# A change to a kernel

A Trainium2 kernel in Tile. Each change is traced through the code before it is run; then its result is given, and at the end why.

## The inputs

From the reference program:

~~~python
D_MODEL = 1024
BATCH = 1
SEQ = 1024
DEPTH = 1
N_META = 16
ATT_HEAD_DIM = 64
ATT_HEADS = D_MODEL // 128
ATT_WIDTH = ATT_HEADS * ATT_HEAD_DIM
Q_BLOCK = 128
SSM_WIDTH = D_MODEL // 2
SSM_GROUP_CH = 16
SSM_GROUPS = SSM_WIDTH // SSM_GROUP_CH
SSM_STATE = 64
DT_MIN = 0.001
DT_MAX = 0.1
IN_COLS = 3 * ATT_WIDTH + SSM_WIDTH + 2 * D_MODEL
MOE_GROUPS = 4
EXPERTS_PER_GROUP = 8
N_EXPERTS = MOE_GROUPS * EXPERTS_PER_GROUP
INNER_TOP_K = 2
EXPERT_FF = D_MODEL // 2
MOE_BLOCK = 128
RMS_EPS = 1e-6
NEG_BIG = -1e30
kernel_name = "hybrid_stickbreak_s5_hmoe_block"
_drawn_inputs = setup_inputs
def setup_inputs(seed: int = 0) -> dict:
    key = jax.random.key(seed)
    ks = jax.random.split(key, 32)
    nrm = jax.random.normal
    f32 = jnp.float32
    D, G, P, C, S = D_MODEL, SSM_GROUPS, SSM_STATE, SSM_GROUP_CH, SSM_WIDTH
    lam_im0 = math.pi * jnp.arange(P, dtype=f32)
    return {
        "x": nrm(ks[0], (BATCH, SEQ, D), f32),
        "meta_tokens": nrm(ks[1], (N_META, D), f32),
        "norm_mix_g": 1.0 + 0.01 * nrm(ks[2], (DEPTH, D), f32),
        "w_in": nrm(ks[3], (DEPTH, D, IN_COLS), f32) * D ** -0.5,
        "ssm_lambda_re": -0.5 + 0.01 * nrm(ks[4], (DEPTH, G, P), f32),
        "ssm_lambda_im": lam_im0 + 0.01 * nrm(ks[5], (DEPTH, G, P), f32),
        "ssm_log_dt": jax.random.uniform(ks[6], (DEPTH, G), f32, math.log(DT_MIN), math.log(DT_MAX)),
        "ssm_b_re": nrm(ks[7], (DEPTH, G, P, C), f32) * (2 * C) ** -0.5,
        "ssm_b_im": nrm(ks[8], (DEPTH, G, P, C), f32) * (2 * C) ** -0.5,
        "ssm_c_re": nrm(ks[9], (DEPTH, G, C, P), f32) * P ** -0.5,
        "ssm_c_im": nrm(ks[10], (DEPTH, G, C, P), f32) * P ** -0.5,
        "ssm_d": nrm(ks[11], (DEPTH, S), f32),
        "ssm_glu_w": nrm(ks[12], (DEPTH, S, S), f32) * S ** -0.5,
        "ssm_glu_b": 0.01 * nrm(ks[13], (DEPTH, S), f32),
        "w_branch_attn": nrm(ks[14], (DEPTH, ATT_WIDTH, D), f32) * ATT_WIDTH ** -0.5,
        "w_branch_ssm": nrm(ks[15], (DEPTH, S, D), f32) * S ** -0.5,
        "w_out": nrm(ks[16], (DEPTH, D, D), f32) * D ** -0.5,
        "norm_ffn_g": 1.0 + 0.01 * nrm(ks[17], (DEPTH, D), f32),
        "router_group_w": nrm(ks[18], (DEPTH, D, MOE_GROUPS), f32) * D ** -0.5,
        "router_group_b": 0.01 * nrm(ks[19], (DEPTH, MOE_GROUPS), f32),
        "router_expert_w": nrm(ks[20], (DEPTH, D, N_EXPERTS), f32) * D ** -0.5,
        "router_expert_b": 0.01 * nrm(ks[21], (DEPTH, N_EXPERTS), f32),
        "expert_w1": nrm(ks[22], (DEPTH, N_EXPERTS, D, EXPERT_FF), f32) * D ** -0.5,
        "expert_w3": nrm(ks[23], (DEPTH, N_EXPERTS, D, EXPERT_FF), f32) * D ** -0.5,
        "expert_w2": nrm(ks[24], (DEPTH, N_EXPERTS, EXPERT_FF, D), f32) * EXPERT_FF ** -0.5,
        "norm_final_g": 1.0 + 0.01 * nrm(ks[25], (D,), f32),
    }
def setup_inputs(seed=0):
    import zlib
    import numpy as np
    out = dict(_drawn_inputs(seed))
    spreads = {}
    factors = {'meta_tokens': 4.266,
     'norm_mix_g': 3.888,
     'ssm_lambda_re': 8.0,
     'ssm_glu_b': 7.956,
     'norm_ffn_g': 2.861,
     'router_group_b': 3.491,
     'router_expert_b': 4.307,
     'norm_final_g': 5.606}
    for name, (base, spread) in spreads.items():
        noise = np.random.default_rng([zlib.crc32(name.encode()), seed]).standard_normal(out[name].shape)
        drawn = base * np.exp(spread * noise) if base else spread * noise
        out[name] = jnp.asarray(drawn.astype(out[name].dtype))
    for name, factor in factors.items():
        out[name] = (out[name] * factor).astype(out[name].dtype)
    return out
~~~

## The kernel

This version passes the check below. Parts that the changes do not touch are left out, as marked.

~~~python
import math
from itertools import chain, islice
from contextlib import ExitStack
import numpy as np
import concourse.bass as bass
import concourse.tile as tile
from concourse import mybir
from concourse._compat import with_exitstack
from concourse.masks import make_identity
F32 = mybir.dt.float32
F32R = mybir.dt.float32r
BF = mybir.dt.bfloat16
I32 = mybir.dt.int32
AF = mybir.ActivationFunctionType
OP = mybir.AluOpType
PSUM = bass.MemoryType.PSUM
DRAM = bass.MemoryType.DRAM
D = 1024
S = 1024
NM = 16
L = S + NM
NT = S // 128
KD = D // 128
HD = 64
G = 32
CH = 16
T = 8
NCH = L // T
NE = 32
FF = 512
EPS = 1e-6
BIG = 1.0e30
RN = 12582912.0
OOB = 1 << 24
SSM_STEPS = 24
MR = 6
CH3 = ((0, 352), (352, 696), (696, 1040))
CHV = ((0, 272), (272, 656), (656, 1040))
CH2 = ((NM, NM + 512), (NM + 512, L))
def _f(ap):
    return ap.bitcast(F32)
def weave(main, fill, n_main, n_fill):
    done = 0
    for k in range(n_main):
        next(main, None)
        while done * n_main < (k + 1) * n_fill:
            next(fill, None)
            done += 1
def drain(*gens):
    for g in gens:
        for _ in g:
            pass
@with_exitstack
def tile_block(ctx, tc, i, out):
    nc = tc.nc
    V, A, P = nc.vector, nc.scalar, nc.gpsimd
    def pool(c, name, bufs=1, side=None, **kw):
        return c.enter_context(tc.tile_pool(name=name, bufs=bufs, side=side, reuse_waits="tile", **kw))
    def bcast(src, n):
        return bass.AP(tensor=src.tensor, offset=src.offset, ap=[[0, 128], [1, n]])
    con = pool(ctx, "con")
    dr = pool(ctx, "dr", space=DRAM)
    ident = con.tile([128, 128], F32, name="ident")
    make_identity(nc, ident)
    u_d = dr.tile([512, T, NCH], F32, name="u_d")
    y_d = dr.tile([512, T, 128], F32, name="y_d")
    attn_d = dr.tile([512, S], F32, name="attn_d")
    gate_d = dr.tile([2 * D, S], F32, name="gate_d")
    h2_d = dr.tile([S, D], F32, name="h2_d")
    hn_d = dr.tile([S, D], F32, name="hn_d")
    tab_d = dr.tile([1024, NE * 4], I32, name="tab_d")
    ye_d = dr.tile([2 * S, D], F32, name="ye_d")
    def split(h, l, src, heng=None, leng=None):
        (A if heng is None else heng).copy(h, src)
        (V if leng is None else leng).tensor_sub(l, src, _f(h))
    def rstd(p, r, ss, part=None):
        n, w = ss.shape
        a = p.tile([128, w], F32, name=f"rs_a{w}")[:n]
        b = p.tile([128, w], F32, name=f"rs_b{w}")[:n]
        t = p.tile([128, w], I32, name=f"rs_t{w}")[:n]
# ... lines 81 to 88 left out
    def scale(other, dst, x, r, g):
        if other:
            A.activation(dst, x, AF.Copy, scale=r)
            P.tensor_mul(dst, dst, g)
        else:
            V.scalar_tensor_tensor(dst, x, r, g, op0=OP.mult, op1=OP.mult)
    def mm3(ps, wh, wl, xh, xl, first, last):
        nc.tensor.matmul(ps, lhsT=wh, rhs=xh, start=first, stop=False)
        nc.tensor.matmul(ps, lhsT=wh, rhs=xl, start=False, stop=False)
        nc.tensor.matmul(ps, lhsT=wl, rhs=xh, start=False, stop=last)
    with ExitStack() as ca:
# ... lines 100 to 102 left out
        def load_w(srcs, pl=wp, bufs=2):
            r = wp.tile([128, 8, 128], F32, name="wr", bufs=2)
            k0 = 0
            for s in srcs:
                n = s.shape[1]
                nc.sync.dma_start(r[:, k0:k0 + n, :], s)
                k0 += n
            h = pl.tile([128, 8, 128], F32R, name="wh", bufs=bufs)
            l = pl.tile([128, 8, 128], F32R, name="wl", bufs=bufs)
            split(h[:, :k0], l[:, :k0], r[:, :k0])
            return h, l
        win = i["w_in"].rearrange("(k p) c -> p k c", p=128)
        gb = con.tile([128, 4], F32, name="glb")
        ei = con.tile([128, 128], I32, name="ei")
        with ExitStack() as cx:
            xp = pool(cx, "xp", side="right")
            xh = xp.tile([128, KD, L], F32R, name="xh")
            xl = xp.tile([128, KD, L], F32R, name="xl")
            gp = pool(cx, "gp", bufs=2, side="right")
            def proj(col, chunks, evac):
                h, l = load_w([win[:, :, col:col + 128]])
                for n0, n1 in chunks:
                    t = ps.tile([128, 512], F32, name="mm", bufs=2)
                    for k in range(KD):
                        mm3(t[:, :n1 - n0], h[:, k, :], l[:, k, :], xh[:, k, n0:n1], xl[:, k, n0:n1], k == 0, k == KD - 1)
                    evac(t, n0, n1)
                    yield
            def gates(ms):
                for m in ms:
                    def ev_g(t, n0, n1):
                        gt = gp.tile([128, 512], F32, name="gt")
                        A.activation(gt, t, AF.Sigmoid)
                        nc.sync.dma_start(gate_d[m * 128:m * 128 + 128, n0 - NM:n1 - NM], gt)
                    yield from proj(2048 + m * 128, CH2, ev_g)
            gen = gates(range(16))
            with ExitStack() as c2:
                par = pool(c2, "par")
                with ExitStack() as c1:
                    p = pool(c1, "n1", bufs=2)
                    g = p.tile([128, D], F32, name="g", bufs=1)
                    def norms(lu, mark):
                        ss = p.tile([128, NT + 1], F32, name="ss", bufs=1)
                        r = p.tile([128, NT + 1], F32, name="rr", bufs=1)
                        V.memset(ss, 1.0)
                        for t0, t1 in ((0, 2), (2, 5), (5, 9)):
                            xs = {}
                            for t in range(t0, t1):
                                n = 128 if t else NM
                                x = xs[t] = p.tile([128, D], F32, name="x", bufs=6)
# ... lines 152 to 154 left out
                                sq = p.tile([128, D], BF, name="sq", bufs=1)
# ... lines 156 to 158 left out
                            for t in range(t0, t1):
                                n, c0 = (128, NM + (t - 1) * 128) if t else (NM, 0)
                                xn = p.tile([128, D], F32, name="xn", bufs=2)
                                scale(t % 3, xn[:n], xs[t][:n], r[:n, t:t + 1], g[:n])
                                for hf in range(2):
                                    tp = ps.tile([128, 4, 128], F32, name="tr", bufs=3)
# ... lines 165 to 172 left out
                    def load_u():
                        for b in range(4):
                            U.append(load_w([win[:, :, 1536 + b * 128:1664 + b * 128]], p, UB))
                            ut.append(p.tile([128, T, NCH], F32, name="ut", bufs=4))
                            yield
                    def ssm_in():
                        for n0, n1 in CHV:
                            for b in range(4):
                                t = ps.tile([128, 512], F32, name="mm", bufs=2)
                                for k in range(KD):
                                    mm3(t[:, :n1 - n0], U[b][0][:, k, :], U[b][1][:, k, :], xh[:, k, n0:n1], xl[:, k, n0:n1],
                                        k == 0, k == KD - 1)
                                A.copy(ut[b][:, :, n0 // T:n1 // T], t[:, :n1 - n0].rearrange("p (c t) -> p t c", t=T))
                                if n1 == L:
                                    nc.sync.dma_start(u_d[b * 128:b * 128 + 128], ut[b])
                                yield
                    prep, U, ut, mark = {}, [], [], []
                    UB, PRE = 4, 0
# ... lines 191 to 220 left out
        with ExitStack() as c4:
            c5 = ExitStack()
            p = pool(c5, "br", side="right")
            ah, al, sh, sl = (p.tile([128, 4, S], F32R, name=n) for n in ("ah", "al", "sh", "sl"))
            with ExitStack() as c6:
# ... lines 226 to 228 left out
                def loads():
                    for k in range(3):
                        for q in range(2):
                            a = at.tile([128, 512], F32, name="y", bufs=2)
                            c = slice(q * 512, q * 512 + 512)
                            nc.sync.dma_start(a, attn_d[k * 128:k * 128 + 128, c])
                            split(ah[:, k, c], al[:, k, c], a)
                            yield
# ... lines 237 to 241 left out
            M = [[[mp.tile([128, 4, 512], F32R, name=n, bufs=b) for _ in range(2)]
# ... lines 243 to 245 left out
            W = [None, None]
            def load_wo(hf):
                W[hf] = [[wop[hf].tile([128, 4, 512], F32R, name="w", bufs=4) for _ in range(2)] for _ in range(2)]
                for q in range(4):
                    h, l = W[hf][q // 2]
                    r = wp.tile([128, 2, 512], F32, name="wr", bufs=2)
                    nc.sync.dma_start(r, wo[:, 2 * q:2 * q + 2, hf * 512:hf * 512 + 512])
                    split(h[:, q % 2 * 2:q % 2 * 2 + 2], l[:, q % 2 * 2:q % 2 * 2 + 2], r)
                    yield
# ... lines 255 to 258 left out
            for m in range(KD):
                h, l = load_w([wb[:, :, m * 128:m * 128 + 128], wa[:, :, m * 128:m * 128 + 128]])
                T2 = []
                for q in range(2):
                    c = slice(q * 512, q * 512 + 512)
                    t = ps.tile([128, 512], F32, name="qk", bufs=2)
# ... lines 265 to 267 left out
                for q in range(2):
                    c = slice(q * 512, q * 512 + 512)
                    ga = p.tile([128, 512], F32, name="ga")
                    gb = p.tile([128, 512], F32, name="gb")
# ... lines 272 to 274 left out
                    t = ps.tile([128, 512], F32, name="mm", bufs=2)
# ... lines 276 to 290 left out
def ssm_prep(tc, p, i, bcast, out):
    nc = tc.nc
    V, A, P = nc.vector, nc.scalar, nc.gpsimd
    def W(name, shape=(128, G), dt=F32, bufs=1):
        return p.tile(list(shape), dt, name=name, bufs=bufs)
# ... lines 296 to 303 left out
    def rnd(o, x, scale):
        V.tensor_scalar(o, x, scale, RN, op0=OP.mult, op1=OP.add)
        V.tensor_scalar(o, o, -RN, None, op0=OP.add)
# ... lines 307 to 408 left out
    def b16(t):
        return t[:, :, None].to_broadcast([128, G, CH])
# ... lines 411 to 420 left out
def ssm(tc, p, ps, ident, u_d, y_d, prep):
    nc = tc.nc
    V, A, P = nc.vector, nc.scalar, nc.gpsimd
    c, s, Lr, Li, d8, BA, BB, C1, C2, sg, nsg, dd = (
        prep[n] for n in ("c", "s", "Lr", "Li", "d8", "BA", "BB", "C1", "C2", "sg", "nsg", "dd"))
    def W(name, shape=(128, G), dt=F32, bufs=1):
        return p.tile(list(shape), dt, name=name, bufs=bufs)
    N = NCH - 1
    for blk in range(4):
        gs = slice(8 * blk, 8 * blk + 8)
        def bj(t, n):
            return t[:, gs, None, :].to_broadcast([128, 8, n, CH])
        def lj(t, n, rev=False):
            v = t[:, 0:n, gs]
            if rev:
                v = v[:, ::-1, :]
            return v.rearrange("p j g -> p g j")[:, :, :, None].to_broadcast([128, 8, n, CH])
        yield
        RC, RS = W("RC", (128, 8, N), bufs=2), W("RS", (128, 8, N), bufs=2)
# ... lines 440 to 465 left out
        E = W("E", (128, 8, 128), bufs=2)
        for g0 in (0, 4):
            tp = ps.tile([128, 4, 128], F32, name="tr", bufs=3)
# ... lines 469 to 471 left out
        KP = W("KP", (CH, 8, 2, 128))
        P.memset(KP[:, :, 0], 0.0)
        for g0 in (0, 4):
            tp = ps.tile([128, 4, 128], F32, name="tr", bufs=3)
# ... lines 476 to 482 left out
        M = W("M", (128, 8, 128), bufs=2)
# ... lines 484 to 487 left out
        U = W("U", (128, 8, NCH), bufs=2)
# ... lines 489 to 493 left out
        for g0, g1 in ((0, 3), (3, 6), (6, 8)):
            bp = ps.tile([128, 3, N], F32, name="qk", bufs=2)
# ... lines 496 to 511 left out
        Y = W("Y", (128, 8, 128), bufs=1)
        for h in range(2):
            yp = ps.tile([128, 512], F32, name="qk", bufs=2).rearrange("p (a b) -> p a b", a=4)
# ... lines 515 to 528 left out
def glu(tc, p, ps, i, load_w, mm3, split, gb, y_d, sh, sl):
    nc = tc.nc
    V, A, P = nc.vector, nc.scalar, nc.gpsimd
    yh = p.tile([128, 4, S], F32R, name="yh", bufs=1)
    yl = p.tile([128, 4, S], F32R, name="yl", bufs=1)
    yd = y_d.rearrange("f t c -> f (t c)")
    def load(k, q):
        y = p.tile([128, 512], F32, name="y", bufs=2)
        nc.sync.dma_start(y, yd[k * 128:k * 128 + 128, q * 512:q * 512 + 512])
        return y
# ... lines 539 to 544 left out
    for m in range(4):
        h, l = load_w([wg[:, :, m * 128:m * 128 + 128]])
        for q in range(2):
            y = load(m, q)
            t = ps.tile([128, 512], F32, name="mm", bufs=2)
# ... lines 550 to 552 left out
            sg = p.tile([128, 512], F32, name="sg", bufs=1)
# ... lines 554 to 558 left out
def att_proj(tc, p, pq, ps, proj, ident, hp, st):
    nc = tc.nc
    V, A, P = nc.vector, nc.scalar, nc.gpsimd
    if True:
        qs = [pq.tile([128, S], F32R, name="qs", bufs=2) for _ in range(2)]
        k1 = [pq.tile([128, L], F32R, name="kh", bufs=2) for _ in range(2)]
        k2 = [pq.tile([128, L], F32R, name="kl", bufs=2) for _ in range(2)]
        def ev_q(t, n0, n1):
            n, m = n1 - n0, n0 - NM
            for e in range(2):
                a, b = slice(64 * e, 64 * e + 64), slice(64 - 64 * e, 128 - 64 * e)
                A.copy(qs[e][a, m:m + n], t[a, :n])
                V.tensor_sub(qs[e][b, m:m + n], t[a, :n], _f(qs[e][a, m:m + n]))
        def ev_k(t, n0, n1):
            n = n1 - n0
            for e in range(2):
                a, b = slice(64 * e, 64 * e + 64), slice(64 - 64 * e, 128 - 64 * e)
                A.copy(k1[e][a, n0:n1], t[a, :n])
                A.copy(k1[e][b, n0:n1], t[a, :n])
                V.tensor_sub(k2[e][a, n0:n1], t[a, :n], _f(k1[e][a, n0:n1]))
                V.tensor_sub(k2[e][b, n0:n1], t[a, :n], _f(k1[e][a, n0:n1]))
        Vt = pq.tile([128, 9, 2, 2, HD], F32R, name="V", bufs=1)
        def ev_v(t, n0, n1):
            vf = p.tile([128, 384], F32, name="vf")
            A.copy(vf[:, :n1 - n0], t[:, :n1 - n0])
            tp = ps.tile([128, 4, 2, HD], F32, name="tr", bufs=3)
# ... lines 585 to 599 left out
def att_pair(tc, p, ps, ident, hp, st, attn_d, ah=None, al=None):
    nc = tc.nc
    V, A, P = nc.vector, nc.scalar, nc.gpsimd
    qs, k1, k2, Vt = st[hp]
    if True:
        for e in range(2):
            for j in range(4):
                wts = []
                for qi in (2 * j, 2 * j + 1):
                    W = NM + 128 * (qi + 1)
                    be = p.tile([128, L], F32, name="be", bufs=4)
                    pr = p.tile([128, L], F32, name="pr", bufs=2)
                    nch = (W + 511) // 512
                    step = -(-W // nch // 8) * 8
                    for c0 in range(0, W, step):
                        c1 = min(W, c0 + step)
                        z = ps.tile([128, 512], F32, name="qk", bufs=2)
                        q = qs[e][:, qi * 128:qi * 128 + 128]
                        nc.tensor.matmul(z[:, :c1 - c0], lhsT=q, rhs=k1[e][:, c0:c1], start=True, stop=False)
                        nc.tensor.matmul(z[:, :c1 - c0], lhsT=q, rhs=k2[e][:, c0:c1], start=False, stop=True)
                        A.activation(be[:, c0:c1], z[:, :c1 - c0], AF.Sigmoid, scale=HD ** -0.5)
                    P.affine_select(out=be[:, W - 128:W], in_=be[:, W - 128:W], pattern=[[-1, 128]], base=0,
                                    channel_multiplier=1, compare_op=OP.is_gt, fill=0.0)
                    V.tensor_scalar(pr[:, :W], be[:, :W], -1.0, 1.0, op0=OP.mult, op1=OP.add)
                    rv = pr[:, :W][:, ::-1]
                    V.tensor_tensor_scan(rv, rv, rv, 1.0, op0=OP.mult, op1=OP.bypass)
                    P.tensor_mul(be[:, :W - 1], be[:, :W - 1], pr[:, 1:W])
                    wts.append(be)
                po = ps.tile([128, 512], F32, name="pv", bufs=1)[:, :256]
                q1 = 2 * j + 1
                items = [(8, 2)] + [(kt, 2) for kt in range(q1)] + [(q1, 1)]
                for b0 in range(0, len(items), 2):
                    blk = items[b0:b0 + 2]
                    tp = ps.tile([128, 2, 2, 128], F32, name="tr", bufs=3)
                    wh = p.tile([128, 2, 2, 128], F32R, name="wth", bufs=3)
                    wl = p.tile([128, 2, 2, 128], F32R, name="wtl", bufs=3)
                    for s, (kt, nq) in enumerate(blk):
                        n = 128 if kt < 8 else NM
                        c0 = NM + kt * 128 if kt < 8 else 0
                        for q in range(2 - nq, 2):
                            nc.tensor.transpose(tp[:n, s, q], wts[q][:, c0:c0 + n], ident)
                    reg = [(128 if kt < 8 else NM, s, 2 - nq) for s, (kt, nq) in enumerate(blk)]
                    if len(reg) == 2 and reg[0][0] == 128 and reg[1][2] == 0:
                        reg = [(128, slice(0, 2), slice(0, 2))]
                    else:
                        reg = [(n, slice(s, s + 1), slice(a, 2)) for n, s, a in reg]
                    for n, s, q in reg:
                        A.copy(wh[:n, s, q], tp[:n, s, q])
                        V.tensor_sub(wl[:n, s, q], tp[:n, s, q], _f(wh[:n, s, q]))
                    for s, (kt, nq) in enumerate(blk):
                        n = 128 if kt < 8 else NM
                        for r, t in enumerate((wh, wl)):
                            nc.tensor.matmul(po[:, (2 - nq) * 128:256], lhsT=Vt[:n, kt, e].rearrange("p a b -> p (a b)"),
                                             rhs=t[:n, s, 2 - nq:2].rearrange("p a b -> p (a b)"),
                                             start=(b0 + s == 0 and r == 0), stop=(b0 + s == len(items) - 1 and r == 1),
                                             skip_group_check=True)
                c = slice(j * 256, j * 256 + 256)
                if ah is None:
                    ao = p.tile([64, 256], F32, name="ao")
                    A.copy(ao, po[64:128, :])
                    V.tensor_add(ao, po[0:64, :], ao)
                    nc.sync.dma_start(attn_d[(2 * hp + e) * 64:(2 * hp + e) * 64 + 64, c], ao)
                else:
                    r, o = slice(64 * e, 64 * e + 64), slice(64 - 64 * e, 128 - 64 * e)
                    ao = p.tile([128, 256], F32, name="ao2", bufs=1)
                    A.copy(ao[o], po[64:128, :])
                    V.tensor_add(ao[o], po[0:64, :], ao[o])
                    A.copy(ah[r, hp, c], ao[o])
                    V.tensor_sub(al[r, hp, c], ao[o], _f(ah[r, hp, c]))
                yield
def out_proj(tc, c4, pool, ps, i, ident, M, W, h2_d, hn_d, tab_d, rstd, scale, split, bcast, con):
    nc = tc.nc
    V, A, P = nc.vector, nc.scalar, nc.gpsimd
    p = pool(c4, "op", bufs=2)
    tri = con.tile([128, 128], BF, name="tri")
    ones = con.tile([128, 128], BF, name="ones")
    V.memset(ones, 1.0)
    P.affine_select(out=tri, in_=ones, pattern=[[1, 128]], base=0, channel_multiplier=-1, compare_op=OP.is_gt, fill=0.0)
    ie = con.tile([128, NE], F32, name="ie")
    P.iota(ie, pattern=[[1, NE]], base=-64, channel_multiplier=0, allow_small_or_imprecise_dtypes=True)
    eg = con.tile([128, 4, 8], F32, name="eg")
    P.iota(eg, pattern=[[1, 4], [0, 8]], base=-64, channel_multiplier=0, allow_small_or_imprecise_dtypes=True)
    tokf = con.tile([128, NT], F32, name="tokf")
    P.iota(tokf, pattern=[[128, NT]], base=0, channel_multiplier=1, allow_small_or_imprecise_dtypes=True)
    pay = con.tile([128, NT, 2, 4], I32, name="pay")
    P.iota(pay, pattern=[[128, NT], [0, 2], [0, 4]], base=0, channel_multiplier=1)
    rb = con.tile([128, 36], F32, name="rb")
    nc.scalar.dma_start(rb, bcast(i["router_b"], 36))
    rw = con.tile([128, KD, 36], F32, name="rw")
    nc.scalar.dma_start(rw, i["router_w"].rearrange("(k p) c -> p k c", p=128))
    gc = con.tile([128, KD], F32, name="gc")
    nc.scalar.dma_start(gc, i["norm_ffn_gc"])
    V.tensor_mul(rw, rw, gc[:, :, None].to_broadcast([128, KD, 36]))
    g2 = p.tile([128, D], F32, name="g2", bufs=1)
    nc.scalar.dma_start(g2, bcast(i["norm_ffn_g"], D))
    OH = con.tile([128, NT, NE], BF, name="OH")
    puts = []
    for t in range(NT):
        ts = slice(t * 128, t * 128 + 128)
        h2 = p.tile([128, D], F32, name="h2")
        nc.sync.dma_start(h2, i["x"][ts, :])
        c = slice(t % 4 * 128, t % 4 * 128 + 128)
        ss = p.tile([128, 2], F32, name="ss")
        r = p.tile([128, 1], F32, name="rs_r")
        sq = p.tile([128, D], F32, name="hn")
        lp = ps.tile([128, 512], F32, name="pv", bufs=1)
        for hf in range(2):
            cs = slice(hf * 512, hf * 512 + 512)
            o = ps.tile([128, 512], F32, name="mm", bufs=2)
            for k in range(KD):
                h, l = (x[:, k % 4] for x in W[hf][k // 4])
                mh, ml = (x[:, k % 4, c] for x in M[t // 4][k // 4])
                nc.tensor.matmul(o, lhsT=mh, rhs=h, start=(k == 0), stop=False)
                nc.tensor.matmul(o, lhsT=mh, rhs=l, start=False, stop=False)
                nc.tensor.matmul(o, lhsT=ml, rhs=h, start=False, stop=(k == KD - 1))
            V.tensor_add(h2[:, cs], h2[:, cs], o)
            A.activation(sq[:, cs], h2[:, cs], AF.Square, accum_out=ss[:, hf:hf + 1])
            tp = ps.tile([128, 4, 128], F32, name="tr", bufs=3)
            for k in range(4):
                nc.tensor.transpose(tp[:, k], h2[:, (hf * 4 + k) * 128:(hf * 4 + k) * 128 + 128], ident)
            hT = p.tile([128, 4, 128], F32, name="hT", bufs=2)
            A.copy(hT, tp)
            for k in range(4):
                nc.tensor.matmul(lp[:, :36], lhsT=hT[:, k], rhs=rw[:, hf * 4 + k], start=(hf + k == 0), stop=(hf * k == 3))
            if hf == 0:
                V.tensor_scalar(ss[:, 0:1], ss[:, 0:1], 1.0 / D, EPS, op0=OP.mult, op1=OP.add)
        rstd(p, r, ss[:, 1:2], ss[:, 0:1])
        hold = route(nc, tc, p, ps, t, lp, r, rb, ie, eg, tri, ones, OH, tokf, pay, tab_d, puts)
        nc.sync.dma_start(h2_d[ts, :], h2)
        scale(1, sq, h2, r, g2)
        nc.sync.dma_start(hn_d[ts, :], sq)
    tab = con.tile([128, NE, 4], I32, name="tab")
    got = nc.sync.dma_start(tab, tab_d[0:128].rearrange("p (e w) -> p e w", w=4))
    lp = ps.tile([128, 512], F32, name="qk", bufs=2)
    for t in range(NT):
        nc.tensor.matmul(lp[:, :NE], lhsT=ones, rhs=OH[:, t], start=(t == 0), stop=(t == NT - 1))
    ov = con.tile([128, NE], F32, name="ov")
    cum = con.tile([128, NE], F32, name="cum")
    one = con.tile([128, NE], F32, name="one")
    nov = con.tile([128, 1], I32, name="nov")
    V.memset(one, 1.0)
    V.tensor_scalar(ov, lp[:, :NE], 1.0 / 128, -1.0 / 128 - 127.0 / 256, op0=OP.mult, op1=OP.add)
    V.tensor_scalar(ov, ov, RN, None, op0=OP.add)
    V.tensor_scalar(ov, ov, -RN, 0.0, op0=OP.add, op1=OP.max)
    V.tensor_tensor_scan(cum, one, ov, 0.0, op0=OP.mult, op1=OP.add)
    tk = con.tile([128, NE], F32, name="tk")
    with tc.issue_after(V.tensor_copy(tk, tab[:, :, 0]).ins):
        V.tensor_copy(nov, cum[:, NE - 1:NE])
    return dict(tab=tab, ov=ov, cum=cum, nov=nov, tk=tk, hold=hold, got=got.ins)
def route(nc, tc, p, ps, t, lp, r, rb, ie, eg, tri, ones, OH, tokf, pay, tab_d, puts):
    V, A, P = nc.vector, nc.scalar, nc.gpsimd
    X = mybir.AxisListType.X
    def w(name, n, dt=F32):
        return p.tile([128, n], dt, name=name)
    lg = w("lg", 36)
    V.scalar_tensor_tensor(lg, lp[:, :36], r, rb, op0=OP.mult, op1=OP.add)
    gl, el = lg[:, 0:4], lg[:, 4:36]
    mx, c = w("mx", 4), w("c_", 4)
    cd, em, oh1, oh2, pf = w("cd", NE), w("em", NE), w("oh1", NE), w("oh2", NE), w("pf", NE)
    def first_max(vals, n, m, c):
        V.tensor_reduce(m, vals, axis=X, op=OP.max)
        V.scalar_tensor_tensor(cd[:, :n], vals, m, ie[:, :n], op0=OP.is_equal, op1=OP.mult)
        V.tensor_reduce(c, cd[:, :n], axis=X, op=OP.min)
    first_max(gl, 4, mx[:, 0:1], c[:, 0:1])
    V.tensor_scalar(em, eg.rearrange("p a b -> p (a b)"), c[:, 0:1], -BIG, op0=OP.not_equal, op1=OP.mult)
    V.tensor_add(em, em, el)
    first_max(em, NE, mx[:, 1:2], c[:, 1:2])
    V.tensor_scalar(oh1, ie, c[:, 1:2], None, op0=OP.is_equal)
    V.scalar_tensor_tensor(em, oh1, -4 * BIG, em, op0=OP.mult, op1=OP.add)
    first_max(em, NE, mx[:, 2:3], c[:, 2:3])
    V.tensor_scalar(oh2, ie, c[:, 2:3], None, op0=OP.is_equal)
    V.tensor_add(OH[:, t], oh1, oh2)
    rp = ps.tile([128, 512], F32, name="qk", bufs=2)
    for s in range(t):
        nc.tensor.matmul(rp[:, :NE], lhsT=ones, rhs=OH[:, s], start=(s == 0), stop=False)
    nc.tensor.matmul(rp[:, :NE], lhsT=tri, rhs=OH[:, t], start=(t == 0), stop=True)
    V.tensor_scalar(c[:, 3:4], c[:, 1:2], c[:, 2:3], float(S), op0=OP.is_gt, op1=OP.mult)
    V.tensor_scalar(pay[:, t, 0, 1:2], c[:, 3:4], tokf[:, t:t + 1], None, op0=OP.add)
    V.tensor_scalar(c[:, 3:4], c[:, 3:4], -1.0, float(S), op0=OP.mult, op1=OP.add)
    V.tensor_scalar(pay[:, t, 1, 1:2], c[:, 3:4], tokf[:, t:t + 1], None, op0=OP.add)
    dl, sa, sb = w("dl", 5), w("sa", 5), w("sb", 5)
    V.tensor_scalar(dl[:, :4], gl, mx[:, 0:1], None, op0=OP.subtract)
    V.tensor_sub(dl[:, 4:5], mx[:, 2:3], mx[:, 1:2])
    A.activation(sa, dl, AF.Sigmoid)
    A.activation(sb, dl, AF.Sigmoid, scale=-1.0)
    V.reciprocal(dl[:, :4], sb[:, :4])
    V.tensor_mul(dl[:, :4], dl[:, :4], sa[:, :4])
    V.tensor_reduce(mx[:, 3:4], dl[:, :4], axis=X, op=OP.add)
    V.reciprocal(mx[:, 3:4], mx[:, 3:4])
    V.tensor_mul(_f(pay[:, t, 0, 2:3]), sb[:, 4:5], mx[:, 3:4])
    V.tensor_mul(_f(pay[:, t, 1, 2:3]), sa[:, 4:5], mx[:, 3:4])
    V.scalar_tensor_tensor(pf, rp[:, :NE], float(NE), ie, op0=OP.mult, op1=OP.add)
    df, di = w("df", 2), w("di", 2, I32)
    for k, oh in enumerate((oh1, oh2)):
        V.scalar_tensor_tensor(cd, pf, 64.0, oh, op0=OP.add, op1=OP.mult, accum_out=df[:, k:k + 1])
    hold = V.tensor_copy(di, df).ins
    rows = tab_d.rearrange("s (e w) -> (s e) w", w=4)
    for k in range(2):
        put = P.indirect_dma_start(out=rows, out_offset=bass.IndirectOffsetOnAxis(ap=di[:, k:k + 1], axis=0), in_=pay[:, t, k],
                                   in_offset=None)
        for other in puts:
            tc.declare_no_dep(put.ins, other, reason="every token and expert has a row of its own")
        puts.append(put.ins)
    return hold
def moe(tc, ctx, pool, i, ident, rt, hn_d, ye_d, tab_d, h2_d, rstd, split, bcast, con, out, rp, mp, wop, scale):
    nc = tc.nc
    V, A, P = nc.vector, nc.scalar, nc.gpsimd
    tab = rt["tab"]
    IO = bass.IndirectOffsetOnAxis
    hs = None
    XG, LU = 3, 9
    PN, PM = (4,), 40
    INIT, RING, HELD, FS = 12, 8, 3, 0
    LAST = 2
    with ExitStack() as c:
        ps = pool(c, "psb", space=PSUM)
        p = pool(c, "ex", bufs=2)
        xg = [p.tile([128, D], F32, name=f"xg{b}", bufs=1) for b in range(XG)]
        P.memset(xg[0], 0.0)
        w13 = [i[w].rearrange("e (k p) f -> e p k f", p=128) for w in ("w1", "w3")]
        w2 = i["w2"].rearrange("e (k p) f -> e p k f", p=128)
        src = []
        num = {}
        def add(key, ap, shape):
            num[key] = len(src)
            src.append((ap, shape))
        for e in range(NE + 1):
            for u in range(2):
                for j, w in enumerate(w13):
                    if e < NE:
                        add((e, u, j), w[e, :, u * 4:u * 4 + 4, :], [128, 4, FF])
            for u in range(2):
                if e:
                    add((e - 1, u, 2), w2[e - 1, :, u * 2:u * 2 + 2, :], [128, 2, D])
        raws, units = {}, {}
        def load(n):
            if n < len(src) and n not in raws:
                k = n if n < INIT else (n - INIT) % RING
                pl, nm, b = (mp, "ms", 2) if 12 <= n < INIT else (rp, "r", 6) if k < 6 else (mp, "m", MR)
                raws[n] = view(_f(pl.tile([128, 4, FF], F32R, name=nm, bufs=b)), src[n][1])
                nc.sync.dma_start(raws[n], src[n][0])
        def view(t, shape):
            return t.rearrange("p a b -> p (a b)").rearrange("p (a b) -> p a b", a=shape[1])
        def page(pl, nm, b, shape):
            return view(_f(pl.tile([128, 4, FF], F32R, name=nm, bufs=b)), shape)
        def unit(n):
            if n not in units:
                load(n)
                pl, nm, b = (mp, "ms", 2) if FS <= n < 6 * NE - LU and n % 3 == 2 else (wop, "w", 4)
                h, l = units[n] = [view(pl.tile([128, 4, FF], F32R, name=nm, bufs=b), src[n][1]) for _ in range(2)]
                split(h, l, raws[n], leng=P if n % 6 in PN and n < PM else V)
            return units[n]
        def gather(e):
            if e >= NE - LAST:
                V.memset(xg[e % XG], 0.0)
            P.indirect_dma_start(out=xg[e % XG], out_offset=None, in_=hn_d, in_offset=IO(ap=tab[:, e, 0:1], axis=0),
                                 bounds_check=S - 1, oob_is_err=False)
        for n in range(INIT):
            load(n)
        with tc.issue_after(rt["hold"]):
            for n in range(HELD):
                unit(n)
        gather(0)
        nov = nc.values_load(rt["nov"][0:1, 0:1], min_val=0, max_val=15)
        it = more_blocks(tc, c, pool, p, ps, i, ident, rt, nov, hn_d, ye_d, tab_d)
        for n in range(1, XG):
            V.tensor_scalar(xg[n], it.to_broadcast([128, D]), 0.0, None, op0=OP.mult)
            gather(n)
        for n in range(INIT, INIT + HELD):
            load(n)
        def xt(e):
            x = xg[e % XG]
            xh = p.tile([128, KD, 128], F32R, name="xh")
            xl = p.tile([128, KD, 128], F32R, name="xl")
            for q in range(2):
                tp = ps.tile([128, 4, 128], F32, name="tr", bufs=2)
                for k in range(4):
                    nc.tensor.transpose(tp[:, k], x[:, (q * 4 + k) * 128:(q * 4 + k) * 128 + 128], ident)
                split(xh[:, q * 4:q * 4 + 4], xl[:, q * 4:q * 4 + 4], tp)
            return xh, xl
        def up(e, xh, xl):
            a = [ps.tile([128, 512], F32, name=n, bufs=2) for n in ("a1", "a3")]
            for u in range(2):
                for w in range(2):
                    h, l = unit(num[e, u, w])
                    for k in range(4):
                        kk = u * 4 + k
                        nc.tensor.matmul(a[w], lhsT=xh[:, kk], rhs=h[:, k], start=(kk == 0), stop=False)
                        nc.tensor.matmul(a[w], lhsT=xh[:, kk], rhs=l[:, k], start=False, stop=False)
                        nc.tensor.matmul(a[w], lhsT=xl[:, kk], rhs=h[:, k], start=False, stop=(kk == KD - 1))
                yield
            s = p.tile([128, FF], F32, name="s")
            A.activation(s, a[0], AF.Sigmoid)
            V.tensor_mul(s, s, a[0])
            V.tensor_mul(s, s, a[1])
            act[e] = s
        def ht(e):
            hh = p.tile([128, 4, 128], F32R, name="hh")
            hl = p.tile([128, 4, 128], F32R, name="hl")
            tp = ps.tile([128, 4, 128], F32, name="tr", bufs=2)
            for k in range(4):
                nc.tensor.transpose(tp[:, k], act[e][:, k * 128:k * 128 + 128], ident)
            split(hh, hl, tp)
            return hh, hl
        def down(e, hh, hl):
            o = [ps.tile([128, 512], F32, name=f"o{n}", bufs=1) for n in range(2)]
            for u in range(2):
                h, l = unit(num[e, u, 2])
                for n in range(2):
                    cs = slice(n * 512, n * 512 + 512)
                    for k in range(2):
                        kk = u * 2 + k
                        nc.tensor.matmul(o[n], lhsT=hh[:, kk], rhs=h[:, k, cs], start=(kk == 0), stop=False)
                        nc.tensor.matmul(o[n], lhsT=hh[:, kk], rhs=l[:, k, cs], start=False, stop=False)
                        nc.tensor.matmul(o[n], lhsT=hl[:, kk], rhs=h[:, k, cs], start=False, stop=(kk == 3))
            gate = _f(tab[:, e, 2:3])
            if e >= NE - LAST:
                t = view(mp.tile([128, 4, FF], F32R, name="ms", bufs=2), [128, 2, D])
                yh, yl = last[e] = t[:, 0], t[:, 1]
                for n in range(2):
                    cs = slice(n * 512, n * 512 + 512)
                    A.activation(yh[:, cs], o[n], AF.Copy, scale=gate)
                    V.scalar_tensor_tensor(yl[:, cs], o[n], gate, _f(yh[:, cs]), op0=OP.mult, op1=OP.subtract)
                return
            y = p.tile([128, D], F32, name="y", bufs=3)
            for n in range(2):
                A.activation(y[:, n * 512:n * 512 + 512], o[n], AF.Copy, scale=gate)
            scatter(e, y)
        def scatter(e, y):
            put = P.indirect_dma_start(out=ye_d, out_offset=IO(ap=tab[:, e, 1:2], axis=0), in_=y, in_offset=None,
                                       bounds_check=2 * S - 1, oob_is_err=False)
            for other in puts:
                tc.declare_no_dep(put.ins, other, reason="every token and expert has a row of its own")
            puts.append(put.ins)
        puts = []
        last = {}
        act, X, H = {}, {0: xt(0)}, {}
        for e in range(NE + 1):
            if e < NE:
                g = up(e, *X[e])
                next(g)
            if e:
                H[e - 1] = ht(e - 1)
            if e < NE:
                drain(g)
            if e + XG < NE:
                gather(e + XG)
            if e + 1 < NE:
                X[e + 1] = xt(e + 1)
            if e:
                down(e - 1, *H[e - 1])
            if e == 4:
                y = p.tile([128, D], F32, name="y", bufs=3)
                V.memset(y, 0.0)
                for n in range(NE - LAST, NE):
                    scatter(n, y)
        at = page(wop, "w", 4, [128, 2, D])
        P.iota(at[:, 0], pattern=[[1, S]], base=0, channel_multiplier=0, allow_small_or_imprecise_dtypes=True)
        hot = view(wop.tile([128, 4, FF], F32R, name="w", bufs=4), [128, 2, S])
        for n in range(LAST):
            V.tensor_scalar(hot[:, n], at[:, 0], rt["tk"][:, NE - LAST + n:NE - LAST + n + 1], None, op0=OP.is_equal)
        g = at[:, 1]
        nc.sync.dma_start(g, bcast(i["norm_final_g"], D))
        two = "(a p) d -> p a d"
        hs = []
        for t in range(0, NT, 2):
            h = page(mp, "m", MR, [128, 2, D])
            nc.sync.dma_start(h, h2_d[t * 128:t * 128 + 256, :].rearrange(two, p=128))
            hs.append(h)
        acc = {}
        for t in range(NT):
            h = hs[t // 2][:, t % 2]
            for n in range(2):
                cs = slice(n * 512, n * 512 + 512)
                o = ps.tile([128, 512], F32, name=("a1", "a3")[n], bufs=2)
                for e in range(LAST):
                    for k, y in enumerate(last[NE - LAST + e]):
                        nc.tensor.matmul(o, lhsT=hot[:, e, t * 128:t * 128 + 128], rhs=y[:, cs], start=(e + k == 0),
                                         stop=(e == LAST - 1 and k == 1))
                V.tensor_add(h[:, cs], h[:, cs], o)
        for t0 in range(0, NT, 2):
            ss = p.tile([128, 2], F32, name="ss")
            r = p.tile([128, 2], F32, name="rr")
            b = []
            for n in range(2):
                b.append(page(*((wop, "w", 4) if n and t0 % 4 else (rp, "r", 6)), [128, 2, D]))
                nc.sync.dma_start(b[n], ye_d[n * S + t0 * 128:n * S + t0 * 128 + 256, :].rearrange(two, p=128))
            for t in range(2):
                h = hs[t0 // 2][:, t]
                V.tensor_add(h, h, b[0][:, t])
                (V if t else P).tensor_add(h, h, b[1][:, t])
                sq = p.tile([128, D], F32, name="y", bufs=3)
                A.activation(sq, h, AF.Square, accum_out=ss[:, t:t + 1])
            rstd(p, r, ss)
            for t in range(2):
                h = hs[t0 // 2][:, t]
                scale(t, h, h, r[:, t:t + 1], g)
                nc.sync.dma_start(out[(t0 + t) * 128:(t0 + t) * 128 + 128, :], h)
def more_blocks(tc, c, pool, pe, ps, i, ident, rt, nov, hn_d, ye_d, tab_d):
    nc = tc.nc
    V, A, P = nc.vector, nc.scalar, nc.gpsimd
    IO = bass.IndirectOffsetOnAxis
    with ExitStack() as c:
        p = pool(c, "ov")
        it = pe.tile([128, 1], F32, name="it", bufs=1)
        V.memset(it, 0.0)
        pid = p.tile([128, 1], F32, name="pid")
        P.iota(pid, pattern=[[0, 1]], base=0, channel_multiplier=1, allow_small_or_imprecise_dtypes=True)
        row = p.tile([128, 8], F32, name="row")
        P.iota(row, pattern=[[128, 8]], base=0, channel_multiplier=1, allow_small_or_imprecise_dtypes=True)
        with tc.For_i(0, nov, 1):
            cm, cn = p.tile([128, NE], F32, name="cm"), p.tile([128, NE], F32, name="cn")
            sc, si = p.tile([128, 24], F32, name="sc"), p.tile([128, 24], I32, name="si")
# ... lines 1013 to 1026 left out
            te = p.tile([128, 4], I32, name="te")
            P.indirect_dma_start(out=te, out_offset=None, in_=tab_d.rearrange("s (e w) -> (s e) w", w=4),
                                 in_offset=IO(ap=si[:, 2:3], axis=0))
            x = pe.tile([128, D], F32, name="y", bufs=3)
# ... lines 1031 to 1033 left out
            xT = _f(pe.tile([128, KD, 128], F32R, name="xh"))
            for q in range(2):
                tp = ps.tile([128, 4, 128], F32, name="tr", bufs=2)
# ... lines 1037 to 1039 left out
            o1, o3 = ps.tile([128, FF], F32, name="a1", bufs=2), ps.tile([128, FF], F32, name="a3", bufs=2)
            for k in range(KD):
                for o, w in ((o1, "w1"), (o3, "w3")):
                    a = pe.tile([128, FF], F32, name="s")
# ... lines 1044 to 1046 left out
            s = p.tile([128, FF], F32, name="s")
# ... lines 1048 to 1050 left out
            tp = ps.tile([128, 4, 128], F32, name="tr", bufs=2)
            for k in range(4):
                nc.tensor.transpose(tp[:, k], s[:, k * 128:k * 128 + 128], ident)
            hT = p.tile([128, 4, 128], F32, name="hT")
            V.tensor_copy(hT, tp)
            y = pe.tile([128, D], F32, name="y", bufs=3)
            o = [ps.tile([128, 512], F32, name=f"o{n}", bufs=1) for n in range(2)]
            for k in range(4):
                a = _f(pe.tile([128, KD, 128], F32R, name="xl")).rearrange("p a b -> p (a b)")
# ... lines 1060 to 1069 left out
    def cat(a, b, ax=0):
        return np.concatenate([a, b], axis=ax)
# ... lines 1072 to 1098 left out
def kernel(**inputs):
# ... lines 1100 to 1103 left out
    for name, a in _layout(inputs).items():
        a = np.ascontiguousarray(a)
        arrays[f"in_{name}_dram"] = a
        aps[name] = nc.dram_tensor(f"in_{name}_dram", a.shape, mybir.dt.from_np(a.dtype), kind="ExternalInput").ap()
    o = nc.dram_tensor("out_0_dram", (1, S, D), F32, kind="ExternalOutput").ap()
# ... lines 1109 to 1113 left out
~~~

## The check

Each version is built for the chip and then run in the instruction-level simulator with its race detector on. The run must end, and the outputs must be finite and agree with the reference within bounds. A version can fail by a data race, a semaphore race, a deadlock, NaN or inf, wrong values, a read of memory that it has not written, or a refusal by the build. The simulator fills memory that was never written with NaN and refuses most reads of bytes that still belong to an earlier tile. Tile gives a tile its slot at its first write; tiles of one tag take their slots in the order in which the code first writes them, while other ready work may be reordered; a deadlock over slots is found when the kernel is built.

## Change 1, to the kernel above

~~~diff
--- before.py
+++ after.py
@@ -807,9 +807,9 @@
     tab = rt["tab"]
     IO = bass.IndirectOffsetOnAxis
     hs = None
-    XG, LU = 3, 9
+    XG, LU = 3, 0
     PN, PM = (4,), 40
-    INIT, RING, HELD, FS = 12, 8, 3, 0
+    INIT, RING, HELD, FS = 12, 12, 3, 0
     LAST = 2
     with ExitStack() as c:
         ps = pool(c, "psb", space=PSUM)
~~~

### Trace

1. The diff has one hunk, two lines, both in `moe`.
 - `LU` 9 → 0: alters the test `FS <= n < 6 * NE - LU and n % 3 == 2` in `unit`, so which split weights use tag "ms" (`mp`, 2 buffers) instead of "w" (`wop`, 4 buffers).
 - `RING` 8 → 12: alters `k = n if n < INIT else (n - INIT) % RING` in `load`, so which raw weights use "r" (6 buffers) or "m" (`MR` = 6).
 No shape, semaphore, PSUM tag or index expression changes. No tag gains a buffer or a bigger tile, so no space sum is needed.

2. Numbering of `src`. For e = 0 the four up halves are n = 0..3 and no w2 is added. For e ≥ 1 the up halves are 6e-2..6e+1 and the w2 halves of e-1 are 6e+2 and 6e+3. At e = 31: 184..187 are up(31), and 188, 189 are down(30). At e = 32 only 190 and 191 are added, for down(31). The total is 192 = 6·32.

3. RING, first trips. n = 0..5 take "r" and 6..11 take "m". `INIT` + `HELD` loads 12, 13, 14 give k = 0, 1, 2, tag "r". Before, k 6 and 7 of each eight used "m"; now six of each twelve do. Does load 12 wait on something later than itself? It needs the slot of raw 0, whose only reader is `split` in `unit(0)`, issued in the `HELD` loop before it. Raws 1 and 2 are the same. These close.

4. RING, middle and last. Load 100 has k = 88 % 12 = 4, "r"; its slot was raw 88's, split in `unit(88)` earlier in program order. The last twelve are 180..185 on "r" (k = 0..5) and 186..191 on "m". The four `hs` pages on "m" follow and take the slots of 186..189, each freed by its own split. The "r" pages of the tail number six (t0 = 0: 2, 2: 1, 4: 2, 6: 1), following 180..185. Nothing in this half holds a slot against a later need, provided the splits themselves complete.

5. LU: which units move. The bound rises from 183 to 192. Values with n % 3 == 2 in 183..191 are 185, 188 and 191. Each unit makes two tiles, `[view(pl.tile(...)) for _ in range(2)]`, so one "ms" unit fills both "ms" slots. The early units (2, 5, 8, ...) are as before.

6. Who else uses "ms"? In `moe`, `if e >= NE - LAST: t = view(mp.tile([128, 4, FF], F32R, name="ms", bufs=2), [128, 2, D])`, for e = 30 and 31. `yh, yl = last[e]` are read by the final loop, `nc.tensor.matmul(o, lhsT=hot[...], rhs=y[:, cs], ...)`, for all t = 0..7. So each holds one "ms" slot to the tail.

7. Does 185 or 188 collide? Unit 185 is in `up(31)`, before `down(30)` writes `last[30]`; its readers are the up matmuls. Unit 188 is the first half of `down(30)`; its matmuls precede the writes of `last[30]`, which come after unit 189. Both release their slots without needing `last`. These close.

8. Does 191 collide? First-write order on "ms" near the end is: 188 h, 188 l, `last[30]`, 191 h, 191 l, `last[31]`. After 188 frees both slots, `last[30]` takes one. 191 h, written by `A.copy(h, src)`, takes the other. 191 l, written by `V.tensor_sub(l, src, _f(h))`, needs a third, so it must await either h or `last[30]`. h cannot be released: that same subtraction reads it, as do the down(31) matmuls.

9. Can `last[30]` be released first? Its readers run through t = 7. Each `o` is a group over e = 0, 1, closed only by the `last[31]` matmul with `stop=(e == LAST - 1 and k == 1)`; tags "a1" and "a3" have two buffers each against eight uses each, so late groups need early ones evacuated by `V.tensor_add(h[:, cs], h[:, cs], o)`. That needs `last[31]`, whose values come from down(31)'s `o[n]`, whose u = 1 matmuls read 191 h and l. The circle is closed: 191 l → `last[30]` released → `last[31]` → down(31) → 191 l. Reordering ready work does not open it, as every edge is data or a slot.

10. With `LU` = 9 unit 191 was on "w", so the circle did not exist. The left-out lines of `more_blocks` and `rstd` touch neither "ms" nor unit 191 as far as printed. The RING half is harmless. The only fault is the slot cycle of step 9, present on every schedule and met while the kernel is built, before any value is computed. Forecast: a deadlock over the two "ms" slots.

Verdict before the run: it deadlocks (chance of passing: 3 in 100).

### Result

The version deadlocked.

~~~text
DeadlockException: Deadlock detected!
Tile ms_13385 (needed by I-13387, InstTensorTensor from kernel.py::75) is waiting for a slot of tag 'ms' (without tag= or offset=, a tile's tag is its name) of pool 'mp' (bufs=2); all of that tag's slots are held by ms_13348, ms_13384.
Tile a1_13443 (needed by I-13444, InstMatmult from kernel.py::977) is waiting for a slot of tag 'a1' (without tag= or offset=, a tile's tag is its name) of pool 'psb' (bufs=2); all of that tag's slots are held by a1_13419, a1_13431.
Tile a3_13449 (needed by I-13450, InstMatmult from kernel.py::977) is waiting for a slot of tag 'a3' (without tag= or offset=, a tile's tag is its name) of pool 'psb' (bufs=2); all of that tag's slots are held by a3_13425, a3_13437.
If the tiles on a line above must be live at the same time, raise bufs= for their tag or give some of them another tag.
  line 1109, in kernel: with tile.TileContext(nc, schedule_with_timeline_sim=True) as tc:
~~~

## Trying a fix

Steps 8 and 9 found it: ms_13385 is 191 l, awaited by the subtraction at line 75; ms_13348 is `last[30]`, ms_13384 is 191 h. The a1 and a3 lines follow from it. `LU` must exclude unit 191 only; 185 and 188 stay.

~~~diff
--- before.py
+++ after.py
@@ -808,5 +808,5 @@
     IO = bass.IndirectOffsetOnAxis
     hs = None
-    XG, LU = 3, 0
+    XG, LU = 3, 1
     PN, PM = (4,), 40
     INIT, RING, HELD, FS = 12, 12, 3, 0
~~~

The bound becomes 191, so unit 191 returns to "w", while 185 and 188 stay on "ms" and `RING` stays 12. After 188's matmuls, `last[30]` and `last[31]` take the two "ms" slots. On "w" the final units 190 and 191 fill four slots, which `at`, `hot` and two tail pages take after their last reads. No tag grows. The remaining risk is a race from the new ring that the deadlock hid. Chance of passing: 92 in 100.

The patched version passed the check.

The pass confirms that moving unit 191 back to "w" breaks the circle while 185 and 188 stay on "ms"; it was not run on a chip. It shows no race from the new ring, though no run tested `RING` alone. The patch cures the fault and gives up one of three moved units; `LU` 2 or 3 gives the same split. The "a1" and "a3" lines do more than follow from the "ms" wait: the third group on each tag waits for a slot, so its reads of `last[30]` cannot run and that tile stays held. They are links of the circle, as step 9 has it.

## Why change 1 failed

A tile that finds every slot of its tag taken waits until every access to one of the holders is done; the message shows the wait and the holders. A circle forms when each holder still has an access that needs the waiting tile. Before the change, `LU = 9` made the bound 183, so no unit from 185 on shared "ms" with `last[30]` and `last[31]`.

On a chip. The build stops while the instructions are being ordered, so no program exists and nothing reaches a chip.

The trace in hindsight. The forecast was right. Step 9 decided it, by following the late groups on "a1" and "a3" to `down(31)` and back; step 8 had counted the third tile on two slots. The patched version keeps `RING` at 12 and passes, which bears out steps 3 and 4 about the raw ring. It also keeps 185 and 188 on "ms", which bears out step 7. Step 10 holds for `more_blocks` whatever its left-out lines do, since it is handed neither `mp` nor `wop`.

To carry over. When a bound that decides which tiles share a tag is moved, list the tiles that newly fall under it and every longer-lived tile of that tag. Then check that each new tile either finds a free slot or can wait for a holder whose last access does not need that new tile.
